# A change to a kernel

A Trainium2 kernel in raw Bass. Each change is traced through the code before it is run; then its result is given, and at the end why.

## The inputs

From the reference program:

~~~python
D_MODEL = 1024
BATCH = 1
SEQ = 1024
DEPTH = 1
CHUNK = 64
N_META = 16
Q_BLOCK = 128
LEAD = Q_BLOCK * ((N_META + Q_BLOCK - 1) // Q_BLOCK)
PAD = LEAD - N_META
MIX = D_MODEL
D_MLSTM = MIX // 2
D_SB = MIX - D_MLSTM
MLSTM_HEADS = 4
MLSTM_DH = D_MLSTM // MLSTM_HEADS
SB_HEADS = 8
SB_DH = D_SB // SB_HEADS
CONV_W = 4
FORGET_BIAS_LO = 3.0
FORGET_BIAS_HI = 6.0
PEER_HEADS = 8
N_KEYS = 128
N_EXPERTS = N_KEYS * N_KEYS
PEER_TOPK = 16
PEER_QDIM = 256
PEER_HALF = PEER_QDIM // 2
TOK_BLOCK = 128
EPS = 1e-6
D_IN_PROJ = 3 * D_MLSTM + 2 * MLSTM_HEADS + 3 * D_SB
kernel_name = 'hybrid_mlstm_stickbreak_peer'
_drawn_inputs = setup_inputs
def setup_inputs(seed: int = 0) -> dict:
    key = jax.random.key(seed)
    ks = jax.random.split(key, 20)
    f32 = jnp.float32
    def nrm(k, shape, scale):
        return jax.random.normal(k, shape, f32) * scale
    H, dh = MLSTM_HEADS, MLSTM_DH
    return {
        'x': nrm(ks[0], (BATCH, SEQ, D_MODEL), 1.0),
        'meta': nrm(ks[1], (N_META, D_MODEL), 1.0),
        'norm_mix_g': 1.0 + nrm(ks[2], (DEPTH, D_MODEL), 0.02),
        'w_in': nrm(ks[3], (DEPTH, D_MODEL, D_IN_PROJ), D_MODEL ** -0.5),
        'conv_w': nrm(ks[4], (DEPTH, CONV_W, D_MLSTM), CONV_W ** -0.5),
        'conv_b': nrm(ks[5], (DEPTH, D_MLSTM), 0.02),
        'w_qm': nrm(ks[6], (DEPTH, H, dh, dh), dh ** -0.5),
        'w_km': nrm(ks[7], (DEPTH, H, dh, dh), dh ** -0.5),
        'b_i': nrm(ks[8], (DEPTH, H), 0.1),
        'b_f': jnp.linspace(FORGET_BIAS_LO, FORGET_BIAS_HI, H, dtype=f32)[None, :] + nrm(ks[9], (DEPTH, H), 0.01),
        'mlstm_skip': 1.0 + nrm(ks[10], (DEPTH, D_MLSTM), 0.02),
        'mlstm_gn_g': 1.0 + nrm(ks[11], (DEPTH, D_MLSTM), 0.02),
        'sb_norm_g': 1.0 + nrm(ks[12], (DEPTH, D_SB), 0.02),
        'w_out': nrm(ks[13], (DEPTH, MIX, D_MODEL), MIX ** -0.5),
        'norm_ffn_g': 1.0 + nrm(ks[14], (DEPTH, D_MODEL), 0.02),
        'w_query': nrm(ks[15], (DEPTH, D_MODEL, PEER_HEADS * PEER_QDIM), D_MODEL ** -0.5),
        'sub_keys': nrm(ks[16], (DEPTH, 2, N_KEYS, PEER_HALF), PEER_HALF ** -0.5),
        'expert_u': nrm(ks[17], (DEPTH, N_EXPERTS, D_MODEL), D_MODEL ** -0.5),
        'expert_v': nrm(ks[18], (DEPTH, N_EXPERTS, D_MODEL), 0.5),
        'norm_final_g': 1.0 + nrm(ks[19], (D_MODEL,), 0.02),
    }
def setup_inputs(seed=0):
    import zlib
    import numpy as np
    out = dict(_drawn_inputs(seed))
    spreads = {}
    factors = {'b_i': 64.0,
     'mlstm_skip': 61.434,
     'mlstm_gn_g': 52.858,
     'sb_norm_g': 38.993,
     'norm_final_g': 22.595,
     'norm_ffn_g': 19.103}
    for name, (base, spread) in spreads.items():
        noise = np.random.default_rng([zlib.crc32(name.encode()), seed]).standard_normal(out[name].shape)
        drawn = base * np.exp(spread * noise) if base else spread * noise
        out[name] = __import__('jax').numpy.asarray(drawn.astype(out[name].dtype))
    for name, factor in factors.items():
        out[name] = (out[name] * factor).astype(out[name].dtype)
    return out
~~~

## The kernel

This version passes the check below. Parts that the changes do not touch are left out, as marked.

~~~python
from contextlib import ExitStack
import concourse.bass as bass
from concourse import mybir
F32 = mybir.dt.float32
BF16 = mybir.dt.bfloat16
I32 = mybir.dt.int32
U32 = mybir.dt.uint32
ALU = mybir.AluOpType
ACT = mybir.ActivationFunctionType
AX_X = mybir.AxisListType.X
P = 128
D = 1024
KC = D // P
SEQ = 1024
N_META = 16
TILES = (P + SEQ) // P
LAST = TILES - 1
# ... lines 18 to 23 left out
PH, TOPK, NKEY = 8, 16, 128
NJ = PH * TOPK
# ... lines 26 to 28 left out
GROUP = 8
GROUPS = NJ // GROUP
RING = 4
PRE = 3
# ... lines 33 to 39 stand in the diff
    if isinstance(value, int) and value <= 0:
        return
    eng.wait_ge(sem, value)
def diagonal(i):
    return isinstance(i, int) and i == 0
class Links:
    def __init__(self, eng, sem, per):
        self.eng, self.sem, self.per, self.base, self.k = eng, sem, per, 0, per
    def at(self, turn):
        assert self.k == self.per, (self.k, self.per)
        self.base, self.k = turn * self.per, 0
# ... lines 51 to 54 left out
def program(nc, xT, xn_in, w_in, w_out, w_queryT, sub_t, mlstm_w, gain_cols, g_ffn, g_final,
            gate_bias, expert_u, expert_v, out):
    with ExitStack() as ctx:
        def sb(name, shape, dt=F32):
            return ctx.enter_context(nc.sbuf_tensor(name, shape, dt))
        def sem(name):
            return ctx.enter_context(nc.semaphore(name))
# ... lines 62 to 64 left out
        res_dram = nc.dram_tensor("res_dram", (TILES, P, D), F32).ap()
# ... lines 66 to 81 left out
        ring_v = part("ring_v").rearrange("p (s d) -> p s d", s=RING)
# ... lines 83 to 118 left out
        def at(a, n):
            return arena[:, a:a + n]
        q_m = at(0, 512).rearrange("p (h t) -> p h t", h=MH)
        k_m = at(512, 512).rearrange("p (h t) -> p h t", h=MH)
        kw = at(1024, 512).rearrange("p (h e) -> p h e", h=MH)
        wexp = at(1536, 512).rearrange("p (h t) -> p h t", h=MH)
        inter = at(2048, 516).rearrange("p (h e) -> p h e", h=MH)
        nd = at(2564, 516).rearrange("p (h e) -> p h e", h=MH)
        m_blk = at(2564, 512)[0:MH, :].rearrange("p (h t) -> p h t", h=MH)
        skip_c = q_m
        hb = k_m
        hsq = at(2048, 512).rearrange("p (h e) -> p h e", h=MH)
        zl = [at(512 * i, 512) for i in range(2)]
        sp_ = [at(1024 + 512 * i, 512) for i in range(2)]
        later = [at(2048 + 512 * i, 512) for i in range(2)]
# ... lines 134 to 145 stand in the diff
        yT = sb("yT", [P, KC, P])
        chosen = sb("chosen", [P, SEQ // P * NJ], I32)
        idx_u = [sb(f"idx_u{i}", [P, GROUP], I32) for i in range(2)]
        idx_v = [sb(f"idx_v{i}", [P, GROUP], I32) for i in range(2)]
        gate_next = sb("gate_next", [P, PH, TOPK])
        gate_now = sb("gate_now", [P, NJ])
        dots = sb("dots", [P, NJ])
        dots8 = sb("dots8", [P, GROUP])
        wgt = sb("wgt", [P, NJ])
        wgt8 = sb("wgt8", [P, GROUP])
        diag = sb("diag", [P, 4, P])
        ident = sb("ident", [P, P])
# ... lines 158 to 160 left out
        before = sb("before", [P, P])
# ... lines 162 to 165 left out
        subT = sb("subT", [P, 2, NKEY])
# ... lines 167 to 186 left out
        hss, hrs, yss, yrs = (small[:, 32 + i:33 + i] for i in range(4))
# ... lines 188 to 198 left out
        gsum = sb("gsum", [P, 2, PH])
        acc = ctx.enter_context(nc.psum_tensor("acc", [P, 2, 512], F32))
        bank = [None, None] + [ctx.enter_context(nc.psum_tensor(f"bank{i}", [P, 512], F32)) for i in range(2, 8)]
        def b4(i):
# ... lines 203 to 209 stand in the diff
                ("so", 1024, MIX), ("vs", 2568, MIX), ("gates", 1536, 2 * MH)]
        w_landed = {n: sem(f"w_landed_{n}") for n, _, _ in COLS}
        x_landed = [sem(f"x_landed{i}") for i in range(2)]
        squared, summed, rs_ready, n_ready = sem("squared"), sem("summed"), sem("rs_ready"), sem("n_ready")
# ... lines 214 to 237 left out
        osq_ready, oss_ready, ors_ready, on_ready, onT_done, ys_ready = (
            sem("osq_ready"), sem("oss_ready"), sem("ors_ready"), sem("on_ready"), sem("onT_done"), sem("ys_ready"))
        x_in, mixed, h_ready, h_stored, hrs_ready, n2_ready, n2T_done, n2T_copied, n2_moved = (
            sem("x_in"), sem("mixed"), sem("h_ready"), sem("h_stored"), sem("hrs_ready"), sem("n2_ready"),
            sem("n2T_done"), sem("n2T_copied"), sem("n2_moved"))
        scores_done, idx_ready, soft_in, soft_exp = sem("scores_done"), sem("idx_ready"), sem("soft_in"), sem("soft_exp")
        scores_free = sem("scores_free")
        dve_m, dve_s, dve_t, dve_e, dve_g = sem("dve_m"), sem("dve_s"), sem("dve_t"), sem("dve_e"), sem("dve_g")
        act_f, act_s, act_o, act_h, act_y = sem("act_f"), sem("act_s"), sem("act_o"), sem("act_h"), sem("act_y")
# ... lines 247 to 253 stand in the diff
        gelu_ready, wgt_ready = sem("gelu_ready"), sem("wgt_ready")
        res_in, acc_read, yrs_ready, y_ready, out_stored = (
            sem("res_in"), sem("acc_read"), sem("yrs_ready"), sem("y_ready"), sem("out_stored"))
        block = ctx.enter_context(nc.Block())
        PSUM_OF = {"u": 2, "ks": 3, "qs": 4, "v": 5, "so": 6, "vs": 7}
        gate_psum = acc[:, 0, 0:2 * MH]
        sum_psum = acc[:, 1, 0:P]
# ... lines 261 to 265 left out
        def project(eng, tile_step):
# ... lines 267 to 271 left out
            tile_step(LAST, 0, LAST // 2)
        def tile_of(dram, T):
            return dram[bass.ds(T, 1)].rearrange("a p n -> (a p) n")
        def wide(ap, shape):
            return ap.unsqueeze(len(shape) - 1).broadcast_to(shape)
        @block.sync
        def _(sp):
            def load_x(T, p):
                sp.dma_start(xT_sb[p], xT[:, bass.ds(T * P, P)].rearrange("(k p) t -> p k t", p=P)).then_inc(
                    x_landed[p], 16)
            load_x(0, 0)
            sp.dma_start(gains[:, :], gain_cols).then_inc(consts_in, 16)
            for n, a, w in COLS:
                sp.dma_start(w_in_sb[:, :, a:a + w],
                             w_in.rearrange("(k p) n -> p k n", p=P)[:, :, a:a + w]).then_inc(w_landed[n], 16)
# ... lines 287 to 307 stand in the diff
                store(2 * k, 0)
                store(2 * k + 1, 1)
            store(6, 0)
            store(7, 1, more=False)
            store(8, 0, more=False)
# ... lines 313 to 325 left out
            def load_mix(T):
                src = tile_of(mix_dram, T)
                lead = isinstance(T, int) and T == 0
                wait(sp, state_ready, T)
                if not lead:
                    wait(sp, ym_ready, T - 1)
                    wait(sp, av_done, units_before(T))
# ... lines 333 to 339 left out
                sp.dma_start(m_top[:, :], top_dram[:, bass.ds(T * P, P)]).then_inc(mix_in, 16)
            def load_kv(T, i):
                c = units_before(T) + i
                kb = T - i
                if not isinstance(kb, int):
                    kb = nc.s_assert_within(kb, 0, LAST, skip_runtime_bounds_check_because="i goes from 1 to T")
                src = tile_of(kv_dram, kb)
                wait(sp, z_done, 2 * c)
                sp.sem_inc(sp_turn, 1)
                sp.dma_start(keys, src[:, 0:MIX].rearrange("p (c s) -> p c s", c=SHP)).then_inc(k_in, 16)
                wait(sp, av_done, c)
                sp.dma_start(vals, src[:, MIX:2 * MIX].rearrange("p (h d) -> p h d", h=SH)).then_inc(v_in, 16)
            def load_res(T):
                sp.wait_ge(av_done, units_before(T + 1))
                sp.wait_ge(later_ready, units_before(T + 1))
                sp.dma_start(hx, xn_in[bass.ds(T * P, P), :]).then_inc(x_in, 16)
                sp.wait_ge(h_ready, T)
                sp.dma_start(tile_of(res_dram, T), hx).then_inc(h_stored, 16)
            def mix_loads(M):
# ... lines 359 to 361 left out
                if not (isinstance(M, int) and M == LAST):
# ... lines 363 to 365 left out
            load_mix(1)
            load_kv(1, 0)
            mix_loads(1)
# ... lines 369 to 380 stand in the diff
            with sp.Fori(3, LAST - 2) as T:
                step(T)
            step(LAST - 2)
            step(LAST - 1, mix=False)
            step(LAST, mix=False)
            step(LAST + 1, mix=False)
            sp.wait_ge(out_stored, 16 * LAST)
            sp.wait_ge(h_stored, 16 * LAST)
        @block.gpsimd
        def _(pool):
# ... lines 391 to 393 left out
            for tile, value in ((ident, 1.0), (ident_h, 1.0), (neg_m, 0.0), (neg_s, 0.0), (before, 1.0),
# ... lines 395 to 401 left out
            select(ident, 1, ALU.is_equal, 0.0)
# ... lines 403 to 415 left out
            def gather(ring, s, landed, free, table, idx, jj, n):
                pool.wait_ge(free, n + 1)
                pool.sem_inc(pool_turn, 1)
                pool.indirect_dma_start(out=ring[:, s, :], out_offset=None, in_=table,
                                        in_offset=bass.IndirectOffsetOnAxis(ap=idx[:, jj:jj + 1], axis=0)
                                        ).then_inc(landed[s], 16)
            def picks(T, g, q, dot, sums):
                a, b = (T - 1) * GROUPS + g, (T - 2) * GROUPS + g
                if dot:
                    pool.wait_ge(idx_ready, (T - 1) * PH + g_head(g, q) + 1)
                    pool.sem_inc(pool_turn, 1)
                    pool.tensor_copy(idx_u[q][:, :], chosen[:, bass.ds((T - 1) * NJ + g * GROUP, GROUP)]).then_inc(
                        idx_u_copied, 1)
                if sums:
                    pool.tensor_copy(idx_v[q][:, :], chosen[:, bass.ds((T - 2) * NJ + g * GROUP, GROUP)]).then_inc(
# ... lines 431 to 433 left out
                if sums:
                    pool.wait_ge(idx_v_copied, b + 1)
                pool.sem_inc(pool_turn, 1)
# ... lines 437 to 444 stand in the diff
                with pool.Fori(0, PH) as h:
                    for q in range(2):
                        picks(T, 2 * h + q, q, dot, sums)
            step(1, sums=False)
            with pool.Fori(2, LAST + 1) as T:
                step(T)
            step(LAST + 1, dot=False)
        def expert_step(eng, T, group, work, mix, route):
            M, R = T + 2, T + 1
            def at_picks(g):
# ... lines 455 to 458 left out
                for key, f in work["mix"].items():
                    if mix and key[0] == g:
                        found.setdefault(key[1], []).append(lambda f=f: f(M))
                return found
            def in_middle(i, h):
                found = {}
                for jj, f in work["blocks"].items():
                    if i is not None:
                        found.setdefault(jj, []).append(lambda f=f: f(M, i))
                for jj, f in work["heads"].items():
# ... lines 469 to 509 left out
        def _(act):
            def copy(out_, in_, scale=1.0):
                return nc.scalar.activation(out_, in_, ACT.Copy, scale=scale)
            act.wait_ge(fills, FILLS)
            act.wait_ge(consts_in, 16 * N_CONSTS)
            Lp = Links(act, act_p, 1)
            def norms(T, p, k):
                act.wait_ge(x_landed[p], 16 * (k + 1))
                wait(act, summed, T)
                nc.scalar.activation(sqT, xT_sb[p], ACT.Square).then_inc(squared, 1)
                act.wait_ge(summed, T + 1)
                wait(act, n_ready, T - 1)
# ... lines 522 to 524 left out
            def tile_step(T, p, k):
                lead = isinstance(T, int) and T == 0
                wait(act, stored[p], 32 * k)
                act.wait_ge(unit_done["u"], T + 1)
                wait(act, hist_moved, T + 1)
                copy(ucat[:, :, 3:], b4(2)).then_inc(unit_taken["u"], 1)
                if not (isinstance(T, int) and T == LAST):
                    norms(T + 1, 1 - p, k + p)
                if not lead:
                    act.wait_ge(unit_done["qs"], T)
                    copy(slot(p, "qs"), bank[4][:, :], SD ** -0.5).then_inc(unit_taken["qs"], 1)
# ... lines 536 to 541 left out
                copy(slot(p, "vs"), bank[7][:, :]).then_inc(unit_taken["vs"], 1)
                act.sem_inc(act_turn, 1)
                act.wait_ge(unit_taken["vs"], T + 1)
                act.sem_inc(staged_act, 1)
# ... lines 546 to 556 left out
            for u in range(4 * PH):
                act.wait_ge(fold_done, u + 1)
                copy(w_qT[:, u // 2, u % 2 * 512:u % 2 * 512 + 512], acc[:, u % 2, :]).then_inc(fold_copied, 1)
            act.wait_ge(rows_ready, 1)
            nc.scalar.activation(rows_wi, rows_wi, ACT.Exp)
            nc.scalar.activation(rows_em, rows_em, ACT.Exp, scale=-1.0)
            nc.scalar.activation(rows_ws, rows_ws, ACT.Exp)
# ... lines 564 to 569 stand in the diff
                act.wait_ge(se_done, T)
                act.wait_ge(now_ready, T + 1)
                wait(act, out_stored, 16 * (T - 4))
                for h in range(MH):
                    last = nc.scalar.activation(wexp[:, h, :], b4(3)[:, h, :], ACT.Exp, bias=now[:, 0, h:h + 1])
                last.then_inc(wexp_ready, 1)
            def scale_inter(T):
                act.wait_ge(hh_done, T)
                wait(act, n2_moved, T - 1)
                for h in range(MH):
                    last = copy(inter[:, h, :], b2(6 + h // 2)[:, h % 2, :], now[:, 1, h:h + 1])
# ... lines 581 to 585 left out
            def rstd_m(T):
                Lf.at(T - 1)
                act.wait_ge(var_ready, T)
                rsqrt(rstd, var, MD).then_inc(rstd_ready, 1)
            def skip_m(T):
                act.wait_ge(dstate_done, T + 1)
                for h in range(MH):
                    last = copy(skip_c[:, h, :], cT[:, h, :], skip_g[:, h:h + 1])
                last.then_inc(skip_ready, 1)
            Ls = Links(act, act_s, 4)
            def ln_z(T, i):
# ... lines 597 to 600 left out
                wait(act, av_done, c)
# ... lines 602 to 612 left out
            def square_o(T):
                act.wait_ge(av_done, units_before(T + 1))
                nc.scalar.activation(osq, bank[5][:, :], ACT.Square).then_inc(osq_ready, 1)
# ... lines 616 to 621 left out
            def copy_ys(T):
                act.wait_ge(onT_done, T)
# ... lines 624 to 627 left out
            def rs_h(T):
# ... lines 629 to 631 left out
                Lh(nc.scalar.activation(hrs, hss, ACT.Ln, scale=1.0 / D, bias=eps[:, :]))
                nc.scalar.activation(hrs, hrs, ACT.Exp, scale=-0.5).then_inc(hrs_ready, 1)
            def copy_n2T(T):
                act.wait_ge(n2T_done, T)
                wait(act, scores_done, PH * (T - 1))
                copy(n2T[:, 0:4, :], b4(2))
                copy(n2T[:, 4:8, :], b4(3)).then_inc(n2T_copied, 1)
# ... lines 639 to 641 left out
            work = {
                "mix": {(0, 2): copy_qk, (0, 5): exp_w, (1, 1): scale_inter, (1, 4): rstd_m, (1, 6): skip_m,
# ... lines 644 to 650 left out
            def begin(T, route, dot, sums):
                if route:
                    wait(act, xs_ready, 2 * T)
                    act.wait_ge(n2_ready, T + 1)
                    copy(n2_next[:, :], hx).then_inc(n2_moved, 1)
# ... lines 656 to 673 stand in the diff
            def end(T, dot, sums):
                if dot:
                    act.wait_ge(u_free, RING + T * NJ)
                    act.wait_ge(dots_moved, T * MIDDLE)
                    nc.scalar.activation(dots[:, :], dots[:, :], ACT.Gelu).then_inc(gelu_ready, 1)
                if sums:
# ... lines 680 to 686 stand in the diff
        @block.vector
        def _(dve):
            def TT(out_, a, b, op):
                return nc.vector.tensor_tensor(out_, a, b, op)
# ... lines 691 to 694 left out
            def STT(out_, a, s, b, op0, op1):
                return nc.vector.scalar_tensor_tensor(out=out_, in0=a, scalar=s, in1=b, op0=op0, op1=op1)
            nc.vector.memset(ucat[:, :, 0:3], 0.0).then_inc(hist_moved, 1)
            dve.wait_ge(fills, FILLS)
            dve.wait_ge(consts_in, 16 * N_CONSTS)
            def normalise(T, p):
                dve.wait_ge(rs_ready, T + 1)
                wait(dve, unit_done["gates"], T - 1)
                for k in range(KC):
                    last = STT(nT[p][:, k, :], xT_sb[p][:, k, :], g_mix[:, k:k + 1], rsT[p], ALU.mult, ALU.mult)
                last.then_inc(n_ready, 1)
            Lp = Links(dve, dve_p, CONV + 5)
            def tile_step(T, p, k):
                lead = isinstance(T, int) and T == 0
                if not (isinstance(T, int) and T == LAST):
# ... lines 710 to 712 left out
                for w in range(CONV):
# ... lines 714 to 719 left out
                    if w == CONV - 1:
                        last.then_inc(conv_ready, 1)
                        dve.wait_ge(conv_ready, T + 1)
                        dve.sem_inc(dve_p, 1)
# ... lines 724 to 727 left out
                wait(dve, stored[p], 32 * k)
# ... lines 729 to 736 left out
                if lead:
                    dve.sem_inc(dve_p, 2)
# ... lines 739 to 744 left out
                TT(graw[:, bass.ds(T, 1), :].rearrange("p a b -> p (a b)"), gate_psum, gbias[:, :],
                   ALU.add).then_inc(unit_taken["gates"], 1)
                dve.wait_ge(unit_taken["gates"], T + 1)
                dve.sem_inc(staged_dve, 1)
# ... lines 749 to 764 left out
            TS(lf[:, 0:MH], lf[:, 0:MH], valid[:, :], ALU.mult).then_inc(gate_in, 1)
# ... lines 766 to 768 left out
            dve.sem_inc(gate_in, 1)
# ... lines 770 to 783 left out
            dve.sem_inc(top_ready, 1)
# ... lines 785 to 793 left out
            dve.sem_inc(rows_ready, 1)
# ... lines 795 to 797 left out
            dve.sem_inc(gate_in, 1)
# ... lines 799 to 802 left out
            dve.sem_inc(gates_ready, 1)
            Lm = Links(dve, dve_m, 9)
            def set_now(T):
                lead = isinstance(T, int) and T == 0
                wait(dve, state_ready, T)
                dve.sem_inc(dve_turn, 1)
                nc.vector.tensor_copy(now[:, :, :], cols[:, :, bass.ds(T * MH, MH)]).then_inc(now_ready, 1)
                dve.wait_ge(now_ready, T + 1)
                dve.wait_ge(mix_in, 32 + 64 * T)
                if not lead:
                    wait(dve, n2_moved, T - 1)
                    TT(m_blk, m_top[:, :].unsqueeze(1).broadcast_to([MH, MH, P]), neg_blk[:, :, :],
                       ALU.mult).then_inc(m_blk_ready, 1)
            def make_kw(T):
                dve.wait_ge(qk_done, T + 1)
                wait(dve, out_stored, 16 * (T - 4))
# ... lines 819 to 821 left out
            def make_p(T):
                dve.wait_ge(wexp_ready, T)
                TT(wexp, b4(2), wexp, ALU.mult).then_inc(p_ready, 1)
# ... lines 825 to 830 left out
            def make_h(T):
# ... lines 832 to 847 left out
                nc.vector.tensor_reduce(var, hsq, AX_X, ALU.add).then_inc(var_ready, 1)
            def make_hn(T):
                dve.wait_ge(rstd_ready, T)
                TT(hb, hb, wide(rstd, [P, MH, MD]), ALU.mult).then_inc(hn_ready, 1)
# ... lines 852 to 858 left out
            def make_sp(T, i):
# ... lines 860 to 866 left out
                if not diagonal(i):
                    dve.sem_inc(dve_s, 1)
# ... lines 869 to 871 left out
                for hg in range(2):
                    v = sp_[hg].rearrange("p (c t) -> p c t", c=SHP)
                    TT(v, v, before[:, :].unsqueeze(1).broadcast_to([P, SHP, P]), ALU.mult).then_inc(sp_ready, 1)
            def add_later(T, i):
# ... lines 876 to 878 left out
                for hg in range(2):
                    if diagonal(i):
                        last = nc.vector.tensor_copy(later[hg], sp_[hg])
                    else:
                        last = TT(later[hg], later[hg], sp_[hg], ALU.add)
                last.then_inc(later_ready, 1)
                dve.wait_ge(later_ready, c + 1)
            def sum_o(T):
                dve.wait_ge(osq_ready, T)
                nc.vector.tensor_reduce(oss, osq.rearrange("p (h d) -> p h d", h=SH), AX_X, ALU.add).then_inc(
                    oss_ready, 1)
            def make_on(T):
                dve.wait_ge(ors_ready, T)
                TT(on.rearrange("p (h d) -> p h d", h=SH), bank[5][:, :].rearrange("p (h d) -> p h d", h=SH),
                   wide(ors, [P, SH, SD]), ALU.mult).then_inc(on_ready, 1)
            def make_h2(T):
                dve.wait_ge(mixed, T)
                dve.wait_ge(x_in, 16 * T)
                for i in range(2):
                    last = TT(hx[:, 512 * i:512 * i + 512], hx[:, 512 * i:512 * i + 512], bank[6 + i][:, :], ALU.add)
                last.then_inc(h_ready, 1)
# ... lines 900 to 905 stand in the diff
                Lt(ins)
                dve.sem_inc(dve_turn, 1)
            def top16(lists):
# ... lines 909 to 921 left out
            def halves(T, h, mix):
                turn = (T - 1) * PH + h
                Lt.at(turn)
                dve.wait_ge(scores_done, turn + 1)
                dve.sem_inc(dve_turn, 1)
                top16([(srt[:, p, :], sri[:, p, :], bank[6][:, p * NKEY:(p + 1) * NKEY],
                        rest[:, p * NKEY:(p + 1) * NKEY]) for p in range(2)])
                dve.sem_inc(scores_free, 1)
# ... lines 930 to 933 left out
            def choose(T, h, mix):
# ... lines 935 to 954 left out
                dve.sem_inc(dve_turn, 1)
                STT(chosen[:, bass.ds((T - 1) * NJ + h * TOPK, TOPK)], sel[:, 0, :], float(NKEY), sel[:, 1, :],
                    ALU.mult, ALU.add).then_inc(idx_ready, 1)
            def TSi(out_, a, s, op):
                return nc.vector.tensor_scalar(out_, a, s, None, op)
            def soften(T):
                dve.wait_ge(idx_ready, PH * T)
                dve.sem_inc(dve_turn, 1)
# ... lines 963 to 965 left out
            def divide(T):
                dve.wait_ge(soft_exp, T)
                Lg.at(T - 1)
                Lg(nc.vector.tensor_reduce(gsum[:, 0, :], gate_next[:, :, :], AX_X, ALU.add))
                Lg(nc.vector.reciprocal(gsum[:, 1, :], gsum[:, 0, :]))
                Lg(TT(gate_next[:, :, :], gate_next[:, :, :], wide(gsum[:, 1, :], [P, PH, TOPK]), ALU.mult))
            work = {
                "mix": {(0, 0): set_now, (0, 3): make_kw, (0, 6): make_p, (1, 2): make_h, (1, 5): make_hn,
# ... lines 974 to 979 left out
            dve.sem_inc(scores_free, 1)
# ... lines 981 to 984 left out
            def begin(T, route, dot, sums):
                if dot:
                    wait(dve, u_free, RING + (T - 1) * NJ)
                    dve.wait_ge(n2_moved, T)
                    dve.sem_inc(dve_turn, 1)
                    nc.vector.tensor_copy(xs[:, :], n2_next[:, :]).then_inc(xs_ready, 1)
# ... lines 991 to 996 stand in the diff
                for jj in range(GROUP):
                    if dot:
                        dve.wait_ge(u_landed[jj % RING], ((T - 1) * GROUPS + g) * (16 * GROUP // RING)
                                    + 16 * (jj // RING + 1))
                        s = ring_u[:, jj % RING, :]
# ... lines 1002 to 1009 stand in the diff
                    nc.vector.tensor_copy(dots[:, bass.ds(g * GROUP, GROUP)], dots8[:, :]).then_inc(dots_moved, 1)
                    dve.wait_ge(dots_moved, (T - 1) * MIDDLE + g - (PRE - 1))
# ... lines 1012 to 1028 stand in the diff
            def mm(out_, lhsT, rhs, start=True, stop=True):
                return nc.tensor.matmul(out_, lhsT, rhs, start=start, stop=stop, skip_group_check=True)
            pe.wait_ge(fills, FILLS)
            def square_sums(T):
                pe.wait_ge(squared, T + 1)
                wait(pe, rs_ready, T)
                for k in range(KC):
                    last = mm(sum_psum, ones[:, :], sqT[:, k, :], k == 0, k == KC - 1)
                last.then_inc(summed, 1)
            def tile_step(T, p, k):
                lead = isinstance(T, int) and T == 0
                pe.wait_ge(n_ready, T + 1)
                for n, a, w in COLS:
# ... lines 1042 to 1045 left out
                    wait(pe, unit_taken[n], t)
                    if n in ("u", "ks", "qs"):
                        for c in range(4):
                            for kk in range(KC):
                                last = mm(b4(PSUM_OF[n])[:, c, :], w_in_sb[:, kk, a + c * P:a + (c + 1) * P],
                                          nT[p][:, kk, :], kk == 0, kk == KC - 1)
                    else:
                        dst = gate_psum if n == "gates" else bank[PSUM_OF[n]][:, :]
                        for kk in range(KC):
                            last = mm(dst, nT[p][:, kk, :], w_in_sb[:, kk, a:a + w], kk == 0, kk == KC - 1)
                    last.then_inc(unit_done[n], 1)
                    if n == "u" and not (isinstance(T, int) and T == LAST):
# ... lines 1058 to 1062 left out
            mm(bank[2][:, 0:W36], tri[:, :], lf).then_inc(gate_pe, 1)
            pe.wait_ge(gate_in, 2)
            pe.wait_ge(unit_taken["qs"], LAST)
            pe.wait_ge(unit_taken["so"], LAST)
            pe.wait_ge(unit_taken["vs"], TILES)
            for T in range(TILES):
                mm(bank[3 + T // 4][0:MH, T % 4 * P:(T % 4 + 1) * P], cols[:, 0, T * MH:(T + 1) * MH], ident[:, :])
            for T in range(TILES):
                last = mm(bank[(6, 7, 2)[T // 4]][0:MH, T % 4 * P:(T % 4 + 1) * P], tmp36[:, T * MH:(T + 1) * MH],
                          ident[:, :])
# ... lines 1073 to 1078 stand in the diff
                wait(pe, fold_copied, u - 1)
                for k in range(KC // 2):
                    last = mm(acc[:, u % 2, k * P:(k + 1) * P],
                              w_qT[:, j, (u % 2 * 4 + k) * P:(u % 2 * 4 + k + 1) * P], subT[:, j % 2, :])
                last.then_inc(fold_done, 1)
            pe.wait_ge(gate_in, 3)
            for n, rows in enumerate((rows_wi, rows_em, rows_ws)):
                for T in range(TILES):
                    mm(bank[3][:, n * W36 + T * MH:n * W36 + (T + 1) * MH], rows[:, T * P:(T + 1) * P],
                       ident[0:MH, 0:MH])
            mm(bank[4][:, 0:W36], ones[0:MH, :], dec_blk).then_inc(gate_pe, 1)
            def qk(T):
                lead = isinstance(T, int) and T == 0
# ... lines 1092 to 1094 left out
                else:
                    wait(pe, n2T_copied, T - 1)
                if not lead:
                    for h in range(MH):
                        mm(b4(2)[:, h, :], w_qk[:, 0, h, :], cT[:, h, :])
                    for h in range(MH):
                        mm(b4(3)[:, h, :], w_qk[:, 1, h, :], cT[:, h, :])
# ... lines 1102 to 1112 left out
            def hh(T):
# ... lines 1114 to 1116 left out
                wait(pe, h_ready, T - 1)
# ... lines 1118 to 1132 left out
            def z(T, i):
# ... lines 1134 to 1138 left out
                wait(pe, a_ready, 2 * c)
# ... lines 1140 to 1168 left out
            def on_t(T):
# ... lines 1170 to 1172 left out
                last.then_inc(onT_done, 1)
# ... lines 1174 to 1194 left out
            def scores(k0, k1):
                def f(T, h, mix):
# ... lines 1197 to 1203 left out
                    for k in range(k0, k1):
                        last = mm(bank[6][:, 0:2 * NKEY].rearrange("p (j n) -> p j n", j=2), n2T[:, k, :],
                                  w_score[:, bass.ds(2 * h, 2), k, :], k == 0, k == KC - 1)
# ... lines 1207 to 1209 left out
            work = {
                "mix": {(0, 1): qk, (0, 4): se, (1, 0): hh, (1, 6): hn_t, (2, 0): lambda T: z(T, 0),
# ... lines 1212 to 1221 left out
            mix_first(work)
            def begin(T, route, dot, sums):
                if sums:
                    wait(pe, acc_read, T - 2)
# ... lines 1226 to 1243 stand in the diff
def kernel(x, meta, norm_mix_g, w_in, conv_w, conv_b, w_qm, w_km, b_i, b_f, mlstm_skip, mlstm_gn_g,
           sb_norm_g, w_out, norm_ffn_g, w_query, sub_keys, expert_u, expert_v, norm_final_g):
    import numpy as np
    import concourse.bacc as bacc
# ... lines 1248 to 1251 left out
    rows = np.concatenate([np.zeros((P - N_META, D), x.dtype), meta, x[0]], axis=0)
    taps = np.asarray(conv_w)[0].reshape(CONV, MH, P).transpose(2, 1, 0).reshape(P, MH * CONV)
    arrays = {
# ... lines 1255 to 1259 left out
        "sub_t": np.asarray(sub_keys)[0].transpose(2, 0, 1),
        "mlstm_w": np.stack([np.asarray(w_qm)[0], np.asarray(w_km)[0]]).transpose(2, 0, 1, 3),
        "gain_cols": np.concatenate([cols(norm_mix_g), cols(mlstm_gn_g), cols(mlstm_skip), cols(sb_norm_g), taps,
                                     cols(conv_b)], axis=1),
        "g_ffn": np.asarray(norm_ffn_g),
        "g_final": np.asarray(norm_final_g)[None],
# ... lines 1266 to 1276 left out
~~~

## The check

Each version is built for the chip and then run in the instruction-level simulator with its race detector on. The run must end, and the outputs must be finite and agree with the reference within bounds. A version can fail by a data race, a semaphore race, a deadlock, NaN or inf, wrong values, a read of memory that it has not written, or a refusal by the build. The simulator fills memory that was never written with NaN and refuses most reads of bytes that still belong to an earlier tile.

## Change 1, to the kernel above

~~~diff
--- before.py
+++ after.py
@@ -33,7 +33,9 @@
 MIDDLE = PH
 POST = GROUPS - PRE - MIDDLE
 FILLS = 11
-N_CONSTS = 6
+N_CONSTS, N_LATE = 2, 3
+PE_PICKS = GROUP // RING * (RING - 1)
+DVE_PICKS = GROUP // RING
 def units_before(T):
     return (T * T + T - 2) // 2
 def wait(eng, sem, value):
@@ -134,12 +136,13 @@
         osq = at(0, 512)
         on = at(512, 512)
         square_out = at(0, 1024)
-        y_res = at(1024, 1024)
+        y_out = at(1024, 1024)
+        g_fin = at(0, 1024)
         hx = at(2048, 1024)
         n2_next = sb("n2_next", [P, D])
         xs = sb("xs", [P, D])
         g_ffn_b = sb("g_ffn_b", [P, D])
-        g_fin_b = sb("g_fin_b", [P, D])
+        y_sum = sb("y_sum", [P, D])
         n2T = sb("n2T", [P, KC, P])
         w_qk = sb("w_qk", [P, 2, MH, MD])
         state = sb("state", [P, MH, MD + 1])
@@ -203,7 +206,7 @@
             return bank[i][:, :].rearrange("p (h t) -> p h t", h=4)
         def b2(i):
             return bank[i][:, 0:2 * (MD + 1)].rearrange("p (h e) -> p h e", h=2)
-        consts_in = sem("consts_in")
+        consts_in, late_in, g_fin_in = sem("consts_in"), sem("late_in"), sem("g_fin_in")
         fill = sem("fill")
         fills = sem("fills")
         COLS = [("u", 0, MIX), ("ks", 2056, MIX), ("qs", 1544, MIX), ("v", 512, MIX),
@@ -247,7 +250,7 @@
         dve_turn, act_turn, pool_turn, sp_turn = sem("dve_turn"), sem("act_turn"), sem("pool_turn"), sem("sp_turn")
         u_landed = [sem(f"u_landed{i}") for i in range(RING)]
         v_landed = [sem(f"v_landed{i}") for i in range(RING)]
-        u_free, v_free = sem("u_free"), sem("v_free")
+        u_free, v_free, v_free_dve = sem("u_free"), sem("v_free"), sem("v_free_dve")
         diag_ready, idx_u_copied, idx_v_copied = sem("diag_ready"), sem("idx_u_copied"), sem("idx_v_copied")
         xs_ready = sem("xs_ready")
         dots_moved, wgt_moved = sem("dots_moved"), sem("wgt_moved")
@@ -287,21 +290,20 @@
                 if n == "u":
                     sp.dma_start(gbias[:, :], gate_bias.broadcast_to([P, 2 * MH])).then_inc(consts_in, 16)
                     load_x(1, 1)
-            sp.dma_start(g_ffn_b[:, :], g_ffn.broadcast_to([P, D])).then_inc(consts_in, 16)
-            sp.dma_start(g_fin_b[:, :], g_final.broadcast_to([P, D])).then_inc(consts_in, 16)
-            sp.dma_start(w_qk[:, :, :, :], mlstm_w).then_inc(consts_in, 16)
-            sp.dma_start(subT[:, :, :], sub_t).then_inc(consts_in, 16)
+            sp.dma_start(w_qk[:, :, :, :], mlstm_w).then_inc(late_in, 16)
+            sp.dma_start(subT[:, :, :], sub_t).then_inc(late_in, 16)
+            sp.dma_start(g_ffn_b[:, :], g_ffn.broadcast_to([P, D])).then_inc(late_in, 16)
             def store(T, p, more=True):
+                if more:
+                    sp.wait_ge(n_ready, T + 1)
+                    sp.wait_ge(squared, T + 1)
+                    load_x(T + 2, p)
                 sp.wait_ge(staged_act, T + 1)
                 sp.wait_ge(staged_dve, T + 1)
                 first = isinstance(T, int) and T == 0
                 n = 2 * MIX if first else 4 * MIX
                 sp.dma_start(tile_of(mix_dram, T)[:, 0:n], stage[p][:, 0:n]).then_inc(stored[p], 16)
                 sp.dma_start(tile_of(kv_dram, T), stage[p][:, 4 * MIX:6 * MIX]).then_inc(stored[p], 16)
-                if more:
-                    sp.wait_ge(n_ready, T + 1)
-                    sp.wait_ge(squared, T + 1)
-                    load_x(T + 2, p)
             store(0, 0)
             store(1, 1)
             with sp.Fori(1, 3) as k:
@@ -369,12 +371,18 @@
             def step(T, mix=True, sums=True):
                 if mix:
                     mix_loads(T + 2)
+                if mix and sums:
+                    sp.wait_ge(hrs_ready, T + 2)
+                    sp.wait_ge(onT_done, T + 2)
+                    sp.dma_start(g_fin, g_final.broadcast_to([P, D])).then_inc(g_fin_in, 16)
+                if not isinstance(T, int) or 1 <= T <= LAST:
+                    wait(sp, acc_read, T - 1)
+                    sp.sem_inc(sp_turn, 1)
+                    sp.wait_ge(h_stored, 16 * T)
+                    sp.dma_start(y_sum[:, :], tile_of(res_dram, T)).then_inc(res_in, 16)
                 if sums:
-                    wait(sp, out_stored, 16 * (T - 2))
-                    sp.wait_ge(h_stored, 16 * (T - 1))
-                    sp.dma_start(y_res, tile_of(res_dram, T - 1)).then_inc(res_in, 16)
                     sp.wait_ge(y_ready, T - 1)
-                    sp.dma_start(out[bass.ds((T - 2) * P, P), :], y_res).then_inc(out_stored, 16)
+                    sp.dma_start(out[bass.ds((T - 2) * P, P), :], y_out).then_inc(out_stored, 16)
             step(0, sums=False)
             step(1, sums=False)
             step(2)
@@ -437,8 +445,12 @@
                 for jj in range(GROUP):
                     if dot:
                         gather(ring_u, jj % RING, u_landed, u_free, expert_u, idx_u[q], jj, a * GROUP + jj)
-                    if sums:
-                        gather(ring_v, jj % RING, v_landed, v_free, expert_v, idx_v[q], jj, b * GROUP + jj)
+                    if sums and jj % RING < RING - 1:
+                        gather(ring_v, jj % RING, v_landed, v_free, expert_v, idx_v[q], jj,
+                               b * PE_PICKS + jj // RING * (RING - 1) + jj % RING)
+                    elif sums:
+                        gather(ring_v, jj % RING, v_landed, v_free_dve, expert_v, idx_v[q], jj,
+                               b * DVE_PICKS + jj // RING)
             def g_head(g, q):
                 return (g - q) // 2
             def step(T, dot=True, sums=True):
@@ -564,6 +576,7 @@
             nc.scalar.activation(dec_row, dec_row, ACT.Exp).then_inc(gate_act, 1)
             def copy_qk(T):
                 act.wait_ge(qk_done, T + 1)
+                wait(act, y_ready, T - 4)
                 copy(q_m, b4(2))
                 copy(k_m, b4(3), MD ** -0.5).then_inc(qk_copied, 1)
             def exp_w(T):
@@ -656,18 +669,19 @@
                 if sums:
                     act.wait_ge(wgt_ready, T - 1)
             def group(T, g, at_pick, dot, sums):
-                n = ((T - 2) * GROUPS + g) * GROUP
+                b = (T - 2) * GROUPS + g
                 fixed = isinstance(g, int)
                 if sums and not fixed:
-                    act.wait_ge(diag_ready, n)
+                    act.wait_ge(diag_ready, b * PE_PICKS)
+                    act.wait_ge(v_free_dve, b * DVE_PICKS + 1)
                     act.sem_inc(act_turn, 1)
                     copy(wgt8[:, :], wgt[:, bass.ds(g * GROUP, GROUP)]).then_inc(wgt_moved, 1)
                     act.wait_ge(wgt_moved, (T - 2) * MIDDLE + g - (PRE - 1))
                 for jj in range(GROUP):
-                    if sums:
-                        act.wait_ge(v_free, n + jj + 1)
+                    if sums and jj % RING < RING - 1:
+                        act.wait_ge(v_free, b * PE_PICKS + jj // RING * (RING - 1) + jj % RING + 1)
                         col = wgt[:, g * GROUP + jj:g * GROUP + jj + 1] if fixed else wgt8[:, jj:jj + 1]
-                        copy(diag[:, jj % 4, :], ident[:, :], col).then_inc(diag_ready, 1)
+                        copy(diag[:, jj % RING, :], ident[:, :], col).then_inc(diag_ready, 1)
                     for f in at_pick.get(jj, ()):
                         f()
             Ly = Links(act, act_y, 2)
@@ -680,7 +694,7 @@
                     act.wait_ge(acc_read, T - 1)
                     Ly.at(T - 2)
                     Ly(nc.scalar.activation(diag[:, :, :].bitcast(BF16)[:, :, 0:P * 2].rearrange("p a b -> p (a b)"),
-                                            y_res, ACT.Square, accum_out=yss))
+                                            y_out, ACT.Square, accum_out=yss))
                     Ly(nc.scalar.activation(yrs, yss, ACT.Ln, scale=1.0 / D, bias=eps[:, :]))
                     nc.scalar.activation(yrs, yrs, ACT.Exp, scale=-0.5).then_inc(yrs_ready, 1)
             expert_steps(act, group, end, begin, work)
@@ -900,6 +914,7 @@
             def make_n2(T):
                 dve.wait_ge(hrs_ready, T)
                 dve.wait_ge(h_stored, 16 * T)
+                dve.wait_ge(late_in, 16 * N_LATE)
                 STT(hx, hx, hrs, g_ffn_b[:, :], ALU.mult, ALU.mult).then_inc(n2_ready, 1)
             Lt = Links(dve, dve_t, 9)
             def LT(ins):
@@ -991,6 +1006,18 @@
                     nc.vector.tensor_copy(gate_now[:, :], gate_next[:, :, :].rearrange("p a b -> p (a b)")).then_inc(
                         xs_ready, 1)
                     dve.wait_ge(xs_ready, 2 * T)
+                if sums:
+                    dve.wait_ge(res_in, 16 * (T - 1))
+            def add_row(T, g, jj):
+                b = (T - 2) * GROUPS + g
+                n = b * DVE_PICKS + jj // RING
+                if not isinstance(g, int):
+                    dve.wait_ge(wgt_moved, (T - 2) * MIDDLE + g - (PRE - 1))
+                dve.wait_ge(v_landed[RING - 1], 16 * (n + 1))
+                dve.wait_ge(v_free_dve, n + 1)
+                dve.sem_inc(dve_turn, 1)
+                col = wgt[:, g * GROUP + jj:g * GROUP + jj + 1] if isinstance(g, int) else wgt8[:, jj:jj + 1]
+                STT(y_sum[:, :], ring_v[:, RING - 1, :], col, y_sum[:, :], ALU.mult, ALU.add).then_inc(v_free_dve, 1)
             def group(T, g, at_pick, dot, sums):
                 a = (T - 1) * GROUPS + g
                 fixed = isinstance(g, int)
@@ -1002,8 +1029,12 @@
                         col = dots[:, g * GROUP + jj:g * GROUP + jj + 1] if fixed else dots8[:, jj:jj + 1]
                         nc.vector.tensor_tensor_reduce(s, s, xs[:, :], 1.0, 0.0, ALU.mult, ALU.add,
                                                        col).then_inc(u_free, 1)
+                    if sums and jj == RING:
+                        add_row(T, g, RING - 1)
                     for f in at_pick.get(jj, ()):
                         f()
+                if sums:
+                    add_row(T, g, GROUP - 1)
                 if dot and not fixed:
                     dve.wait_ge(u_free, RING + (a + 1) * GROUP)
                     dve.sem_inc(dve_turn, 1)
@@ -1012,17 +1043,23 @@
             def end(T, dot, sums):
                 if dot:
                     dve.wait_ge(gelu_ready, T)
+                    if sums:
+                        dve.wait_ge(v_free_dve, 1 + (T - 1) * GROUPS * DVE_PICKS)
+                        dve.sem_inc(dve_turn, 1)
                     TT(wgt[:, :], dots[:, :], gate_now[:, :], ALU.mult).then_inc(wgt_ready, 1)
                     dve.wait_ge(wgt_ready, T)
                 if sums:
-                    dve.wait_ge(v_free, RING + (T - 1) * NJ)
-                    dve.wait_ge(res_in, 16 * (T - 1))
-                    TT(y_res, acc[:, :, :].rearrange("p a b -> p (a b)"), y_res, ALU.add).then_inc(
+                    dve.wait_ge(v_free, RING - 1 + (T - 1) * GROUPS * PE_PICKS)
+                    dve.wait_ge(v_free_dve, 1 + (T - 1) * GROUPS * DVE_PICKS)
+                    wait(dve, out_stored, 16 * (T - 2))
+                    TT(y_out, acc[:, :, :].rearrange("p a b -> p (a b)"), y_sum[:, :], ALU.add).then_inc(
                         acc_read, 1)
                     dve.wait_ge(yrs_ready, T - 1)
                     dve.wait_ge(acc_read, T - 1)
-                    STT(y_res, y_res, yrs, g_fin_b[:, :], ALU.mult, ALU.mult).then_inc(y_ready, 1)
+                    dve.wait_ge(g_fin_in, 16 * (T - 1) if not isinstance(T, int) or T < LAST - 2 else 16 * (LAST - 3))
+                    STT(y_out, y_out, yrs, g_fin, ALU.mult, ALU.mult).then_inc(y_ready, 1)
             dve.sem_inc(u_free, RING)
+            dve.sem_inc(v_free_dve, 1)
             expert_steps(dve, group, end, begin, work)
         @block.tensor
         def _(pe):
@@ -1073,6 +1110,7 @@
             last.then_inc(gate_pe, 1)
             pe.wait_ge(unit_taken["gates"], TILES)
             pe.wait_ge(rs_ready, TILES)
+            pe.wait_ge(late_in, 16 * N_LATE)
             for u in range(4 * PH):
                 j = u // 2
                 pe.wait_ge(w_q_landed[j // (2 * PH // 4)], 16)
@@ -1226,18 +1264,18 @@
             def group(T, g, at_pick, dot, sums):
                 b = (T - 2) * GROUPS + g
                 for jj in range(GROUP):
-                    if sums:
-                        pe.wait_ge(diag_ready, b * GROUP + jj + 1)
+                    if sums and jj % RING < RING - 1:
+                        pe.wait_ge(diag_ready, b * PE_PICKS + jj // RING * (RING - 1) + jj % RING + 1)
                         pe.wait_ge(v_landed[jj % RING], b * (16 * GROUP // RING) + 16 * (jj // RING + 1))
                         first = isinstance(g, int) and g == 0 and jj == 0
-                        final = isinstance(g, int) and g == GROUPS - 1 and jj == GROUP - 1
+                        final = isinstance(g, int) and g == GROUPS - 1 and jj == GROUP - 2
                         for n in range(2):
-                            last = mm(acc[:, n, :], diag[:, jj % 4, :], ring_v[:, jj % RING, n * 512:(n + 1) * 512],
+                            last = mm(acc[:, n, :], diag[:, jj % RING, :], ring_v[:, jj % RING, n * 512:(n + 1) * 512],
                                       first, final)
                         last.then_inc(v_free, 1)
                     for f in at_pick.get(jj, ()):
                         f()
-            pe.sem_inc(v_free, RING)
+            pe.sem_inc(v_free, RING - 1)
             expert_steps(pe, group, lambda T, dot, sums: None, begin, work)
 _ARGS = ["xT", "xn_in", "w_in", "w_out", "w_queryT", "sub_t", "mlstm_w", "gain_cols", "g_ffn", "g_final",
          "gate_bias", "expert_u", "expert_v"]
~~~

### Trace

1. The diff in order.
 - Constants: `N_CONSTS` 6 to 2, `N_LATE` 3, `PE_PICKS` 6, `DVE_PICKS` 2.
 - Arena: `y_res` becomes `y_out` (1024..2047), `g_fin` is new at 0..1023. `g_fin_b` goes; `y_sum` of equal size comes.
 - New semaphores `late_in`, `g_fin_in`, `v_free_dve`.
 - Sync: late constants, `load_x` moved earlier in `store`, `g_fin` load, residual load into `y_sum`.
 - Pool: ring slot 3 waits on `v_free_dve`.
 - Scalar: `copy_qk` wait, `wgt8` wait, three diag picks in four.
 - Vector: `late_in`, `res_in`, `add_row`, new waits in `end`.
 - Tensor: `late_in`, six picks per group, `final` at jj 6, initial credit 3.

2. Constants. `consts_in` is now raised by `gains` and `gbias` only, 32, equal to 16 * 2. `late_in` is raised by `w_qk`, `subT`, `g_ffn_b`, 48. Does anyone read those before 48? Tensor waits 48 before the fold loop that reads `subT`, and its `qk` comes later in the same stream. `make_n2` waits 48 before `g_ffn_b`. Both waits take the full total.

3. `store`. `load_x(T + 2, p)` overwrites `xT_sb[p]` after `n_ready` T+1 and `squared` T+1, the same two waits as before. The readers of tile T are the Square and `normalise`, so both are finished. Could Sync hang? The normalisation of tile T precedes its staging, so the moved waits ask for nothing from the later store. At T=6 tile 8 is loaded; 7 and 8 pass `more=False`.

4. Ring credits. Pool's jj=3 gather has n = 2b and jj=7 has 2b+1, waiting `v_free_dve` n+1. The vector stream starts with one credit. b=0: gather 0 needs 1, `add_row` needs `v_landed[3]` 16 and `v_free_dve` 1, then raises it to 2; gather 1 needs 2, row 1 needs 32 landed. Each group lands slot 3 twice, so b=20 starts at n=40 and needs 656; the counts agree. For slots 0..2, pick n waits `v_free` n+1 with credit 3: n=3 needs 4, which is pick 0 consumed, the same slot. Group b=20, jj=6: n = 120+3+2 = 125, needing 126, which is pick 122 (jj=2) consumed. Diag slots 0..2 use the same numbers.

5. Tensor accumulation. The first `mm` is at g=0, jj=0; the final one at g=15, jj=6, the last pick not in slot 3. The `v_landed[jj % RING]` counts still advance 32 per group. End totals: `v_free` 3 + (T-1)*96 and `v_free_dve` 1 + (T-1)*32; at T=2 these are 99 and 33, matching 16 groups.

6. `wgt8`. Scalar writes it in the middle groups and Vector now reads it. Could it be overwritten early? Scalar waits `v_free_dve` b*2+1, which is every row through group b-1. Vector waits `wgt_moved` (T-2)*8 + g - 2; at g=3, T=2 this is 1, and at g=10 it is 8. `wgt` itself is rewritten in `end` after `gelu_ready` (Scalar's copies precede the Gelu in its FIFO) and after all rows via `v_free_dve`.

7. `y_sum`. Sync step T loads tile T after `acc_read` T-1 and `h_stored` 16*T. Step 1 loads tile 1 with no `acc_read` wait; `begin(2)` waits `res_in` 16. Step 2 waits `acc_read` 1, raised by the add that reads `y_sum` in `end(2)`, then loads tile 2 for `begin(3)`. Step 8 loads tile 8; step 9 loads none. Does the in-place STT see its own predecessor? The Vector page of the Trainium skill warns that the drain does not make same-engine read-after-write safe; `dve.wait_ge(v_free_dve, n + 1)` precedes each row, and `end` waits the total. The first row follows the `res_in` wait in `begin`.
 Could a later `h_stored` DMA fill the count 16*T? `make_n2` of a tile waits for its own store before the next tile's `h_ready`, which Sync waits for before the next store, so stores are spaced.

8. `g_fin`. It lies over `q_m`, `k_m`, `zl`, `osq`, `on`, `square_out`. Sync step T loads it after `hrs_ready` T+2 and `onT_done` T+2. The first follows `square_out` and, through `h_ready` and `mixed`, the matrix work of that mix; the second finishes Tensor's reads of `on`. The next printed writer is `copy_qk(T+3)`, in step T+1, which waits `y_ready` T-1: the STT in `end(T)` that reads `g_fin`. For M=5 that is `y_ready` 1, raised at T=2.
 Loads happen for T=2..6, five in all. Vector asks 16, 32, 48, 64, 80, then 16*(8-3)=80 for T=7, 8, 9. Mixes end at M=8 in step 6, so the last copy remains intact as far as printed uses show.

9. `y_out`. `end(T)` writes it after `out_stored` 16*(T-2); at T=3 that is 16, the first output. The next mix's `kw` and `wexp` writers wait `out_stored` 16*(M-4), with M=T+3 giving 16*(T-1), the store of that step. Earlier readers of `sp_` are ahead of `mixed`, which Vector waits in `make_h2`. One output store is in flight at a time because of the same wait.

10. Cycles. Sync in step T waits for `hrs_ready`, then `acc_read`, then `y_ready`, all produced in step T; `begin(T)` needs only the load issued in step T-1 right after `end(T-1)`'s `acc_read`. `g_fin` is issued before the `acc_read` wait, so `end(T)` gets it. Row 3 runs after dot jj=4; Pool issues that slot's gather before u jj=4. Row 7 needs Pool past jj=6, hence Tensor's pick jj=2 of the same group, which is earlier work. Scalar's middle wait is on the previous group's rows. Could a mix function at an omitted pick invert this? The first printed keys run forward: `set_now` (0,0), `qk` (0,1), `copy_qk` (0,2), `make_kw` (0,3); part of the table is left out.

11. Operands. `add_row` is an STT on SBUF operands, with a `[P, 1]` column scalar and equal start partitions; no PSUM is involved. The final TT takes one PSUM input, `acc`, and one SBUF input. Both are within the engine's stated limits. `idx_v` reuse: Pool has waited for group g-2's consumption through group g-1's credits, on both counters, before recopying.

12. Weighing. No printed line leaves a fault open. The riskiest new access is the `g_fin` DMA over the live arena, closed behind it by `wait(act, y_ready, T - 4)` and before it by `hrs_ready` and `onT_done`. Remaining doubt lies in omitted scheduling lines. The forecast is a pass.

Verdict before the run: it passes the check (chance of passing: 82 in 100).

### Result

The version passed the check.

## Why change 1 passed

A near version failed with a data race:

~~~text
RaceCondition: Single-core race (core 0)
WRITE(wgt) without proper synchronization with prior op READ(wgt) which is DVE instruction #1749, but this WRITE is only synchronized with DVE instructions through #1748.
Prior Instruction I-5365 : DVE TensorScalarPtr out=[dt.float32@y_sum_set:[[1024, 128], [1, 1024]]] in=[dt.float32@work_set+7168:[[14348, 128], [1, 1024]], dt.float32@wgt_set+127:[[128, 128], [1, 1]], dt.float32@y_sum_set:[[1024, 128], [1, 1024]]] op0=AluOpType.mult reverse0=False op1=AluOpType.add reverse1=False apply_transpose=False is_tensor_scalar_addr=False is_scalar_tensor_tensor=True is_tensor_tensor_scan=False negate_second_output=False  update:S[v_free_dve]++1
[cut]
~~~

From that version to this one:

~~~diff
--- before.py
+++ after.py
@@ -1044,4 +1044,7 @@
                 if dot:
                     dve.wait_ge(gelu_ready, T)
+                    if sums:
+                        dve.wait_ge(v_free_dve, 1 + (T - 1) * GROUPS * DVE_PICKS)
+                        dve.sem_inc(dve_turn, 1)
                     TT(wgt[:, :], dots[:, :], gate_now[:, :], ALU.mult).then_inc(wgt_ready, 1)
                     dve.wait_ge(wgt_ready, T)
~~~

The tightest place is the end of a Vector step, where `wgt` is rewritten just after its last reader. `add_row(T, g, GROUP - 1)` at g = 15 reads column 15*8 + 7 = 127 of `wgt`. `end` then writes all of `wgt` with `TT(wgt[:, :], dots[:, :], gate_now[:, :], ALU.mult)`.

`dve.wait_ge(gelu_ready, T)` orders Scalar's work, but does not show that Vector's last row has finished. The line that does is `dve.wait_ge(v_free_dve, 1 + (T - 1) * GROUPS * DVE_PICKS)`. At T = 2 it asks 1 + 16*2 = 33, the value the 32nd row leaves.

The near version lacked that wait before the write; its own `v_free_dve` wait came only afterwards, in the `if sums` that follows the write. The message names the reader: a DVE instruction with `y_sum` as output and `wgt_set+127` as scalar, raising `v_free_dve`. The WRITE was synchronised with DVE only through #1748, one short of #1749. The message as shown does not print the writing instruction; that `TT` is the only printed line that writes `wgt`, and the repair stands directly before it.

The deciding rule comes from the message: two Vector instructions that clash still need a wait or an explicit drain between them. The Vector page of the Trainium skill measures a related hazard, read-after-write; for a write after a read it gives no measurement. On a chip, not run.

The trace in hindsight. The forecast was right. Step 6 decided it: `wgt` is rewritten "after all rows via `v_free_dve`", and step 5 has the right total, 33 at T = 2. It closed the exact pair of the near version's message, though in one clause and without naming column 127.



Step 10 left the order of the mix functions partly to omitted lines, and steps 8 and 9 leaned on omitted bodies for the last uses of `square_out` and `sp_`. The result settles these for the simulator: no deadlock and no race on the arena was found. It settles nothing about the chip.

To carry over. When work that reads a per-step buffer moves onto the engine that also rewrites that buffer, check that a wait that covers the last reader, or an explicit drain, stands before the rewrite, since a wait on another engine's progress may stop one instruction short.
